# A change to a kernel

A Trainium2 kernel in Tile. Each change is traced through the code before it is run; then its result is given, and at the end why.

## The inputs

From the reference program:

~~~python
D_MODEL = 2048
BATCH = 1
SEQ = 512
DEPTH = 1
ATTN_WIDTH = D_MODEL // 2
ATTN_HEAD_DIM = 128
ATTN_HEADS = ATTN_WIDTH // ATTN_HEAD_DIM
DILATED_BRANCHES = ((128, 1), (512, 4), (2048, 16))
ROPE_THETA = 500000.0
ROPE_DIM = ATTN_HEAD_DIM // 4
HG_WIDTH = D_MODEL - ATTN_WIDTH
HG_EXPAND = 128
HG_HEADS = HG_WIDTH // HG_EXPAND
HG_CHUNK = 64
MIX_WIDTH = ATTN_WIDTH + HG_WIDTH
IN_COLS = 3 * ATTN_WIDTH + 4 * HG_WIDTH
D_FF = 4 * D_MODEL
N_MOD = 6
EPS = 1e-6
kernel_name = 'hybrid_dilated_attn_hgrn2_block'
_drawn_inputs = setup_inputs
def setup_inputs(seed: int = 0) -> dict:
    key = jax.random.key(seed)
    ks = jax.random.split(key, 20)
    f32 = jnp.float32
    nrm = lambda k, shape, scale: jax.random.normal(k, shape, f32) * scale
    gain = lambda k, shape: 1.0 + 0.05 * jax.random.normal(k, shape, f32)
    x = jax.random.normal(ks[0], (BATCH, SEQ, D_MODEL), f32)
    c = jax.random.normal(ks[1], (BATCH, D_MODEL), f32)
    positions = (jnp.arange(SEQ, dtype=jnp.int32)[None, :]
                 + jax.random.randint(ks[2], (BATCH, 1), 0, 4096, dtype=jnp.int32))
    return {
        'x': x,
        'c': c,
        'positions': positions,
        'norm1_w': gain(ks[3], (DEPTH, D_MODEL)),
        'w_ada': nrm(ks[4], (DEPTH, D_MODEL, N_MOD * D_MODEL), 0.5 * D_MODEL ** -0.5),
        'b_ada': nrm(ks[5], (DEPTH, N_MOD * D_MODEL), 0.02),
        'w_in': nrm(ks[6], (DEPTH, D_MODEL, IN_COLS), D_MODEL ** -0.5),
        'q_norm_w': gain(ks[7], (DEPTH, ATTN_HEAD_DIM)),
        'k_norm_w': gain(ks[8], (DEPTH, ATTN_HEAD_DIM)),
        'attn_out_norm_w': gain(ks[9], (DEPTH, ATTN_WIDTH)),
        'hg_lb_logits': nrm(ks[10], (DEPTH + 1, HG_WIDTH), 0.5),
        'hg_norm_w': gain(ks[11], (DEPTH, HG_EXPAND)),
        'w_out': nrm(ks[12], (DEPTH, MIX_WIDTH, D_MODEL), MIX_WIDTH ** -0.5),
        'norm2_w': gain(ks[13], (DEPTH, D_MODEL)),
        'w_ff1': nrm(ks[14], (DEPTH, D_MODEL, D_FF), D_MODEL ** -0.5),
        'w_ff2': nrm(ks[15], (DEPTH, D_FF, D_MODEL), D_FF ** -0.5),
    }
def setup_inputs(seed=0):
    import zlib
    import numpy as np
    out = dict(_drawn_inputs(seed))
    spreads = {}
    factors = {'norm1_w': 4.863,
     'q_norm_w': 8.0,
     'k_norm_w': 8.0,
     'attn_out_norm_w': 31.162,
     'hg_lb_logits': 7.483,
     'hg_norm_w': 7.366,
     'norm2_w': 8.0}
    for name, (base, spread) in spreads.items():
        noise = np.random.default_rng([zlib.crc32(name.encode()), seed]).standard_normal(out[name].shape)
        drawn = base * np.exp(spread * noise) if base else spread * noise
        out[name] = __import__('jax').numpy.asarray(drawn.astype(out[name].dtype))
    for name, factor in factors.items():
        out[name] = (out[name] * factor).astype(out[name].dtype)
    return out
~~~

## The kernel

This version passes the check below. Parts that the changes do not touch are left out, as marked.

~~~python
from contextlib import ExitStack
import concourse.bass as bass
import concourse.tile as tile
from concourse import mybir
from concourse._compat import with_exitstack
from concourse.masks import make_identity
F32 = mybir.dt.float32
F32R = mybir.dt.float32r
I32 = mybir.dt.int32
AF = mybir.ActivationFunctionType
ALU = mybir.AluOpType
AX = mybir.AxisListType
P = 128
D = 2048
S = 512
NK = D // P
NT = S // P
AH = 8
HH = 8
DH = 128
FF = 4 * D
EPS = 1e-6
MAGIC = 12582912.0
# ... lines 24 to 27 left out
NLEV = 6
QS = float(DH) ** -0.5
def _split(nc, pool, src, n=512, eng=None):
    hi = pool.tile([P, 512], F32R, name="whi", tag="whi")[:, 0:n]
    lo = pool.tile([P, 512], F32R, name="wlo", tag="wlo")[:, 0:n]
    nc.scalar.copy(hi, src)
    (eng or nc.vector).tensor_tensor(lo, src, hi.bitcast(F32), op=ALU.subtract)
    return hi, lo
@with_exitstack
def hybrid_block(ctx, tc, x, c, positions, norm1_w, w_ada, b_ada, w_in, q_norm_w, k_norm_w,
                 attn_out_norm_w, hg_lb_logits, hg_norm_w, w_out, norm2_w, w_ff1, w_ff2,
                 lnc, hgmask, inv_freq, out):
    nc = tc.nc
    pe, dve, act, pool = nc.tensor, nc.vector, nc.scalar, nc.gpsimd
    x_t = x[0].rearrange("(t p) d -> p t d", p=P)
    o_t = out[0].rearrange("(t p) d -> p t d", p=P)
# ... lines 44 to 48 left out
    const = ctx.enter_context(tc.tile_pool(name="const", bufs=1))
    pw = ctx.enter_context(ExitStack())
    wr = pw.enter_context(tc.tile_pool(name="wr", bufs=4))
    pa = ctx.enter_context(ExitStack())
    ca = pa.enter_context(tc.tile_pool(name="ca", bufs=1))
    dr = ctx.enter_context(tc.tile_pool(name="dr", bufs=1, space=bass.MemoryType.DRAM))
    ps = ctx.enter_context(tc.tile_pool(name="ps", bufs=4, space=bass.MemoryType.PSUM))
    def bank(name, tag="bg"):
        return ps.tile([P, 512], F32, name=name, tag=tag)
    ident = const.tile([P, P], F32, name="ident")
    make_identity(nc, ident)
    mhalf = const.tile([P, 32], F32, name="mhalf")
    pool.memset(mhalf, -0.5)
    crow = ca.tile([P, P], F32, name="crow", tag="rows")
    nc.sync.dma_start(crow[0:NK], c[0].rearrange("(r p) -> r p", p=P))
    nc.sync.dma_start(crow[NK:2 * NK], norm1_w[0].rearrange("(r p) -> r p", p=P))
    nc.sync.dma_start(crow[2 * NK:P], b_ada[0].rearrange("(r p) -> r p", p=P))
    ps_c = bank("ps_c")
    pe.transpose(ps_c[:, 0:P], crow, ident)
    n1c = const.tile([P, NK], F32, name="n1c")
    dve.tensor_copy(n1c, ps_c[:, NK:2 * NK])
    bcol = const.tile([P, 96], F32, name="bcol")
    dve.tensor_copy(bcol, ps_c[:, 2 * NK:P])
    sc = const.tile([P, NK], F32, name="sc")
    sig_ready = act.activation(sc, ps_c[:, 0:NK], AF.Sigmoid)
    sc_ready = dve.tensor_tensor(sc, ps_c[:, 0:NK], sc, op=ALU.mult)
    rows = ca.tile([P, P], F32, name="rows", tag="rows")
    pool.memset(rows, 0.0)
    posi = ca.tile([NT, P], I32, name="posi")
    pool.dma_start(rows[0:16], norm2_w[0].rearrange("(r p) -> r p", p=P))
    pool.dma_start(rows[16:24], attn_out_norm_w[0].rearrange("(r p) -> r p", p=P))
    pool.dma_start(rows[24:40], hg_lb_logits.rearrange("l (r p) -> (l r) p", p=P))
    pool.dma_start(rows[40:41], hg_norm_w)
    pool.dma_start(posi, positions[0].rearrange("(r p) -> r p", p=P))
    cols = const.tile([P, 48], F32, name="cols")
    n2c, aoc, hgc, posc = cols[:, 0:16], cols[:, 16:24], cols[:, 40:41], cols[:, 44:48]
    rw = ca.tile([P, 2, 32], F32, name="rw")
    wcol = ca.tile([P, 2], F32, name="wcol")
    for i, w in enumerate((q_norm_w, k_norm_w)):
        pool.dma_start(rw[:, i], w[:, 0:32].broadcast_to([P, 32]))
        pool.dma_start(wcol[:, i:i + 1], w.rearrange("o p -> p o"))
    pool.memset(wcol[0:32], 1.0)
    lnc_sb = ca.tile([P, 512], F32, name="lnc_sb")
    pool.dma_start(lnc_sb, lnc)
    hgm = ca.tile([P, NLEV, 32], F32, name="hgm")
    pool.dma_start(hgm, hgmask.rearrange("p (l t) -> p l t", t=32))
    ifq = ca.tile([P, 16], F32, name="ifq")
    pool.dma_start(ifq, inv_freq.broadcast_to([P, 16]))
    def gemv(view, vec, col0, n=512, early=False):
        accs = [(work("acc") if early else gv.tile([P, 512], F32, name="acc"))[:, 0:n] for _ in range(2)]
        nk = 512 // n
        for k0 in range(0, NK, nk):
            raw = spare.pop(0) if early and spare else slot("araw") if early else gv.tile([P, 512], F32, name="araw", bufs=4)
            raw = raw.rearrange("p (k n) -> p k n", n=n)
            nc.sync.dma_start(raw, view[:, k0:k0 + nk, col0:col0 + n])
            for k in range(k0, k0 + nk):
                acc = accs[k % 2]
                if k < 2:
                    dve.tensor_scalar(acc, raw[:, k - k0], vec[:, k:k + 1], None, op0=ALU.mult)
                else:
                    dve.scalar_tensor_tensor(acc, raw[:, k - k0], vec[:, k:k + 1], acc, op0=ALU.mult, op1=ALU.add)
            yield
        gemv.acc = accs
    def run_all(g):
        for _ in g:
            pass
        return gemv.acc
    def to_cols(accs, dst):
        nb = accs[0].shape[1] // P
        parts = 1 if nb == 4 else 2
        if parts == 1:
            dve.tensor_tensor(accs[0], accs[0], accs[1], op=ALU.add)
        yield
        pc = bank("pc")
        for j in range(nb):
            for u in range(parts):
                c = (j * parts + u) * P
                pe.transpose(pc[:, c:c + P], accs[u][:, j * P:(j + 1) * P], ident)
        for j in range(nb):
            c = pc[:, j * parts * P:(j + 1) * parts * P]
            act.activation(c, c, AF.Copy, accum_out=dst[:, j:j + 1])
    g1c = const.tile([P, NK], F32, name="g1c")
    s1c = const.tile([P, NK], F32, name="s1c")
    g2c = const.tile([P, NK], F32, name="g2c")
    s2c = const.tile([P, NK], F32, name="s2c")
    gcol = const.tile([P, NK], F32, name="gcol")
    def mod_cols(kind, b, dst, nw, n=512, early=False):
        for _ in gemv(ada_v, sc, kind * D + b * n, n, early):
            yield
        nb = n // P
        d = dst[:, b * nb:(b + 1) * nb]
        yield from to_cols(gemv.acc, d)
        dve.tensor_tensor(d, d, bcol[:, kind * NK + b * nb:kind * NK + (b + 1) * nb], op=ALU.add)
        if nw is not None:
            mod_cols.last = dve.scalar_tensor_tensor(d, d, 1.0, nw[:, b * nb:(b + 1) * nb], op0=ALU.add, op1=ALU.mult)
        yield
    def mod_rows(kind, dst):
        col = gcol
        for b in range(4):
            yield from mod_cols(kind, b, col, None)
        for _ in range(3):
            yield
        pr = bank("pr")
        pe.transpose(pr[0:NK, 0:P], col, ident)
        row = work("row")
        act.copy(row[0:NK, 0:P], pr[0:NK, 0:P])
        nc.sync.dma_start(dst.rearrange("o (r p) -> (o r) p", p=P), row[0:NK, 0:P])
        yield
    def load_w(view, k0, c0, n=512, eng=None, ahead=True, raws=None):
        with tc.high_priority() if ahead else ExitStack():
            raw = wr.tile([P, 2, n], F32, name="wraw", tag="raw", bufs=4)
            nc.sync.dma_start(raw, view[:, k0:k0 + 2, c0:c0 + n])
            if raws is not None:
                raws[:] = [raw[:, 0], raw[:, 1]]
            return [_split(nc, wr, raw[:, j], n, eng if j else None) for j in range(2)]
    def tok_mm(banks, hi, lo, whi, wlo, first, last):
        for ti in range(NT):
            ts = slice(ti * P, (ti + 1) * P)
            pe.matmul(banks[ti], lhsT=hi[:, ts], rhs=whi, start=first, stop=False)
            pe.matmul(banks[ti], lhsT=hi[:, ts], rhs=wlo, start=False, stop=False)
            pe.matmul(banks[ti], lhsT=lo[:, ts], rhs=whi, start=False, stop=last)
    def ch_mm(banks, hi, lo, whi, wlo, first, last):
        for j in range(len(banks)):
            js = slice(j * P, (j + 1) * P)
            pe.matmul(banks[j], lhsT=whi[:, js], rhs=hi, start=first, stop=False)
            pe.matmul(banks[j], lhsT=whi[:, js], rhs=lo, start=False, stop=False)
            pe.matmul(banks[j], lhsT=wlo[:, js], rhs=hi, start=False, stop=last)
    def rstd_of(dst, ss, n, inv_n):
        dve.tensor_scalar(dst, ss, inv_n, EPS, op0=ALU.mult, op1=ALU.add)
        pool.tensor_tensor(dst, dst, mhalf[:, 0:n], op=ALU.pow)
    io = pa.enter_context(tc.tile_pool(name="io", bufs=30))
    pk = ctx.enter_context(ExitStack())
    gv = pk.enter_context(tc.tile_pool(name="gv", bufs=2))
    wk = pk.enter_context(tc.tile_pool(name="wk", bufs=8))
    atp = pk.enter_context(tc.tile_pool(name="atp", bufs=1))
    sm = pk.enter_context(tc.tile_pool(name="sm", bufs=4))
    edge = ctx.enter_context(tc.tile_pool(name="edge", bufs=1, side="right"))
    edge.tile([P, 24], F32, name="edge_pad")
    ph1 = ctx.enter_context(ExitStack())
    ph0 = ctx.enter_context(ExitStack())
    hp1 = ph1.enter_context(tc.tile_pool(name="hp1", bufs=1, side="right"))
    hp0 = ph0.enter_context(tc.tile_pool(name="hp0", bufs=1, side="right"))
    def slot(name, dt=F32):
        return io.tile([P, 512], dt, name=name, tag="io")
    def work(name, dt=F32):
        return wk.tile([P, 512], dt, name=name, tag="wk")
    def pair(i):
        return [(hp0, hp1)[i % 2].tile([P, S], F32R, name=f"{c}{i}", tag=f"{c}{i}") for c in ("hi", "lo")]
    def split_to(hl, src):
        act.copy(hl[0], src)
        dve.tensor_tensor(hl[1], src, hl[0].bitcast(F32), op=ALU.subtract)
    for i in (*range(0, NK, 2), *range(1, NK, 2)):
        pair(i)
    hhi, hlo, spare = [], [], []
    first_scale = mod_cols(1, 0, g1c, n1c, 256, True)
    for _ in range(8):
        next(first_scale)
    xs = [[slot("xs") for _ in range(4)] for _ in range(NT)]
    ssx = sm.tile([P, NT, 4], F32, name="ssx", bufs=1)
    rx = sm.tile([P, NT], F32, name="rx", bufs=1)
# ... lines 209 to 211 left out
    for q in range(4):
        for ti in range(NT):
            jk = work("jk")
            with tc.issue_after(sc_ready.ins), tc.issue_after(sig_ready.ins):
                if q == 3 and ti % 2:
                    dve.tensor_tensor_reduce(jk, xs[ti][q], xs[ti][q], op0=ALU.mult, op1=ALU.add, scale=1.0, scalar=0.0,
                                             accum_out=ssx[:, ti, q:q + 1])
                else:
                    act.activation(jk, xs[ti][q], AF.Square, accum_out=ssx[:, ti, q:q + 1])
    dve.tensor_reduce(rx, ssx, axis=AX.X, op=ALU.add)
    rstd_of(rx, rx, NT, 1.0 / D)
    run_all(first_scale)
    second_scale = mod_cols(1, 1, g1c, n1c, 256, True)
    spare.extend((hp0, hp1)[k % 2].tile([P, 512], F32, name="araw", tag=f"{c}{k}")
                 for k in range(8, NK) for c in ("hi", "lo"))
    for _ in range(8):
        next(second_scale)
    xnT = []
    for q in range(4):
# ... lines 231 to 235 left out
        for j in range(4):
            pt = bank("ptx")
            for ti in range(NT):
                pe.transpose(pt[:, ti * P:(ti + 1) * P], xs[ti][q][:, j * P:(j + 1) * P], ident)
            t = slot("xnT")
            act.copy(t, pt)
            xnT.append(t)
    def first_groups(c_f, c_q, before, after):
        bt = [bank("prj", tag="mm") for _ in range(4)]
        bc = [bank("prc") for _ in range(2)]
        for k0 in range(0, NK, 2):
            before(k0)
            wt = load_w(win_v, k0, c_f, ahead=False)
            wc = load_w(win_v, k0, c_q, 256, None, ahead=False)
            for j in range(2):
                k = k0 + j
# ... lines 252 to 255 left out
    def scale_block(k0):
        if k0 == 0:
            run_all(second_scale)
        elif k0 < 14:
            run_all(mod_cols(1, k0 // 2 + 1, g1c, n1c, 256, True))
        for k in (k0, k0 + 1):
            scaled(k)
    def shift_start(k0):
        if k0 == 14:
            for _ in range(12):
                bg_step()
    shift_done, behind = set(), []
    def shift_gen(b):
        yield from mod_cols(0, b, s1c, None, 512, True)
        shift_done.add(b)
    def shift_block(k0):
        behind.extend((k0, k0 + 1))
        for _ in range(8):
            bg_step()
        while k0 == NK - 2 and len(shift_done) < 4:
            bg_step()
        for k in [k for k in behind if k // 4 in shift_done]:
            shifted(k)
            behind.remove(k)
    def scaled(k):
        for l, t in zip((hhi, hlo), pair(k)):
            l.append(t)
        act.activation(xnT[k], xnT[k], AF.Copy, scale=g1c[:, k:k + 1])
        act.copy(hhi[k], xnT[k])
        dve.tensor_tensor(hlo[k], xnT[k], hhi[k].bitcast(F32), op=ALU.subtract)
    def shifted(k):
        act.activation(hhi[k], xnT[k], AF.Identity, bias=s1c[:, k:k + 1])
        act.activation(xnT[k], xnT[k], AF.Identity, bias=s1c[:, k:k + 1])
        dve.tensor_tensor(hlo[k], xnT[k], hhi[k].bitcast(F32), op=ALU.subtract)
    bgw = []
    def bg_step():
        while bgw:
            try:
                return next(bgw[0])
            except StopIteration:
                bgw.pop(0)
    tasks = []
    def tick(n=1):
        for _ in range(n):
            while tasks:
                try:
                    next(tasks[0])
                    break
                except StopIteration:
                    tasks.pop(0)
    owed = [0.0]
    def project(c0, mm, rate=1.85, after=None):
        banks = [bank("prj", tag="mm") for _ in range(4)]
        for k0 in range(0, NK, 2):
            for j, (whi, wlo) in enumerate(load_w(win_v, k0, c0, 512, None)):
                k = k0 + j
                mm(banks, hhi[k], hlo[k], whi, wlo, k == 0, k == NK - 1)
                tick()
                owed[0] += rate
# ... lines 315 to 323 left out
    def split_mix():
        if len(mixp) == NK or mix[korder[len(mixp)]] is None:
            return False
        mixp.append(pair(len(mixp)))
        split_to(mixp[-1], mix[korder[len(mixp) - 1]])
        return True
    def split_early(k):
        if k >= 8 and len(mixp) < k - 1:
            split_mix()
    def evac(banks, name):
        ts = []
        for ti in range(NT):
            t = slot(name)
            with tc.high_priority():
                act.copy(t, banks[ti])
            ts.append(t)
        return ts
    def qk_norm(ts, i, rs):
        for ti in range(NT):
            jk = wk.tile([P, 512], F32, name="jk", tag="ev", bufs=2)
            for h in range(4):
                hs = slice(h * DH, (h + 1) * DH)
                act.activation(jk[:, hs], ts[ti][:, hs], AF.Square, accum_out=rs[:, ti, h:h + 1])
            tv = ts[ti].rearrange("p (h d) -> p h d", d=DH)
            x1, x2 = tv[:, :, 0:16], tv[:, :, 16:32]
            r = sm.tile([P, 4, 4, 16], F32, name="rot", bufs=2)
# ... lines 350 to 365 left out
    def qk(c0, name, i):
        ts = evac(project(c0, tok_mm), name)
        rs = sm.tile([P, NT, 4], F32, name=f"rs{i}", bufs=2)
        bgw.insert(0, qk_norm(ts, i, rs))
        return ts if i else (ts, rs)
    def attention(qr, ks, vs):
        qs, rsq = qr
        place = {3: (0, 0), 2: (1, 0), 0: (1, 384), 1: (2, 0)}
        def heads_t(h):
            tT = []
            for i, src in enumerate((qs, ks)):
                pt = bank("ptq")
                for ti in range(NT):
                    pe.transpose(pt[:, ti * P:(ti + 1) * P], src[ti][:, h * DH:(h + 1) * DH], ident)
                t = work("qT")
                act.activation(t, pt, AF.Copy, scale=wcol[:, i:i + 1])
                tT.append(t)
            return tT
        def scores(h, qT, kT):
            lsum = sm.tile([P, NT], F32, name="lsum")
            m = sm.tile([P, NT], F32, name="m")
# ... lines 387 to 416 left out
        def values(h, p_sb, lsum):
            hs = slice(h * DH, (h + 1) * DH)
            po = bank("po")
            for ti in range(NT):
                b, o = place[ti]
                for sj in range(ti + 1):
                    pe.matmul(po[:, ti * P:(ti + 1) * P], lhsT=p_sb[b][:, o + sj * P:o + (sj + 1) * P],
                              rhs=vs[sj][:, hs], start=sj == 0, stop=sj == ti)
            dve.reciprocal(lsum, lsum)
            for ti in range(NT):
                dve.tensor_scalar(qs[ti][:, hs], po[:, ti * P:(ti + 1) * P], lsum[:, ti:ti + 1], None, op0=ALU.mult)
# ... lines 428 to 442 left out
    def attention_out(aos):
        ssa = sm.tile([P, NT, 2], F32, name="ssa", bufs=1)
        ra = sm.tile([P, NT], F32, name="ra", bufs=1)
        for ti in range(NT):
            for u in range(2):
                jk = wk.tile([P, 512], F32, name="jk", tag="ev", bufs=2)
# ... lines 449 to 459 left out
    def to_mix(k, src, hs, wcol):
        pt = bank("ptm")
        for ti in range(NT):
            pe.transpose(pt[:, ti * P:(ti + 1) * P], src[ti][:, hs], ident)
        mix[k] = slot("mix")
        act.activation(mix[k], pt, AF.Identity, scale=wcol)
    at_bufs = []
    def forget(hd, src, f, bias=0.0):
        act.activation(f, src, AF.Sigmoid, bias=bias)
        dve.tensor_scalar(f, f, omlb[:, hd:hd + 1], lb[:, hd:hd + 1], op0=ALU.mult, op1=ALU.add)
    def hgrn_q(ht):
# ... lines 471 to 477 left out
        for q in qs:
            sg = wk.tile([P, 512], F32, name="sg", tag="ev", bufs=2)
# ... lines 480 to 482 left out
        return qs
    def blocks32(dst, lhs, rhs):
        for b in range(16):
            r0 = (b % 4) * 32
            bs = slice(b * 32, b * 32 + 32)
            pe.matmul(dst[r0:r0 + 32, (b // 4) * 32:(b // 4) * 32 + 32], lhsT=lhs[:, bs], rhs=rhs[:, bs],
                      start=True, stop=True)
    def hgrn_head(h, f, q, vs, ss):
        hs = slice(h * DH, (h + 1) * DH)
        AT = at_bufs[h % 2]
        far_sb = atp.tile([P, 6, P], F32, name="far_sb")
# ... lines 494 to 496 left out
        near = sm.tile([P, 4, 32], F32, name="near", bufs=2)
        def level(L):
            with tc.high_priority(offset=400):
                return level_ops(L)
# ... lines 501 to 517 left out
        def masked(src, l0, nl):
            mt = work("mt")[:, 0:nl * P].rearrange("p (l b t) -> p l b t", l=nl, t=32)
            for l in range(nl):
                dve.tensor_tensor(mt[:, l], src[:, l], hgm[:, l0 + l:l0 + l + 1].broadcast_to([P, 4, 32]), op=ALU.mult)
            if nl == 4:
                dve.tensor_tensor(mt[:, 0:2], mt[:, 0:2], mt[:, 2:4], op=ALU.add)
            return mt
# ... lines 525 to 580 left out
        for i, at in enumerate(((0, 1), (2, 3), (0, 2), (0, 3), (1, 2), (1, 3))):
# ... lines 582 to 592 left out
    def hgrn(fs, qs, vs, rs):
        ss = sm.tile([P, 4, NT], F32, name="hss", bufs=2)
        for h in range(4):
            yield from hgrn_head(h, fs[h], qs[h], vs, ss)
        rstd_of(rs.rearrange("p t h -> p (t h)"), ss.rearrange("p t h -> p (t h)"), 16, 1.0 / DH)
    def hg_gate(ht):
# ... lines 599 to 605 left out
        for g in gs:
            sg = wk.tile([P, 512], F32, name="sg", tag="ev", bufs=2)
# ... lines 608 to 610 left out
        return gs
    def hg_out(ht, gs, os_, rs):
        for _ in range(3):
            yield
        for h in range(4):
            hs = slice(h * DH, (h + 1) * DH)
            for ti in range(NT):
                dve.scalar_tensor_tensor(gs[ti][:, hs], os_[h][:, ti * P:(ti + 1) * P], rs[:, h, ti:ti + 1],
                                         gs[ti][:, hs], op0=ALU.mult, op1=ALU.mult)
            yield
            to_mix(8 + ht * 4 + h, gs, hs, hgc)
# ... lines 622 to 624 left out
    gate1 = dr.tile([1, D], F32, name="gate1")
    gate2 = dr.tile([1, D], F32, name="gate2")
# ... lines 627 to 630 left out
    for i in range(2):
        at = ca.tile([P, 4, P], F32, name=f"AT{i}")
        pool.memset(at, 0.0)
        at_bufs.append(at)
    def keep(banks, name, scale=1.0):
        ts = []
        for b in banks:
            t = slot(name)
            act.activation(t, b, AF.Copy, scale=scale)
            ts.append(t)
        return ts
    def shift_through(col0):
        yield from gemv(win_v, s1c, col0, early=col0 < 4096 + 512)
        col = sm.tile([P, 8], F32, name="scol", bufs=2)
        yield from to_cols(gemv.acc, col[:, 0:4])
        for h in range(4):
            if col0 == 3072:
                dve.tensor_scalar(col[:, 4 + h:5 + h], col[:, h:h + 1], QS, None, op0=ALU.mult)
                sg = wk.tile([P, 512], F32, name="sg", tag="ev", bufs=2)
                act.activation(sg, hq0[h], AF.Sigmoid, scale=1.0 / QS, bias=col[:, h:h + 1])
                dve.scalar_tensor_tensor(hq0[h], hq0[h], col[:, 4 + h:5 + h], sg, op0=ALU.add, op1=ALU.mult)
            else:
# ... lines 653 to 659 left out
    with tc.issue_after(mod_cols.last.ins):
        posf = ca.tile([NT, P], F32, name="posf")
        dve.tensor_copy(posf, posi)
        ps_v = bank("ps_v")
        pe.transpose(ps_v[:, 0:P], rows, ident)
        pe.transpose(ps_v[:, P:P + NT], posf, ident[0:NT, 0:NT])
        dve.tensor_copy(cols[:, 0:41], ps_v[:, 0:41])
        dve.tensor_copy(posc, ps_v[:, P:P + NT])
        lbm = ca.tile([P, 8], F32, name="lbm")
        lbe = ca.tile([P, 16], F32, name="lbe")
        lb = ca.tile([P, 8], F32, name="lb")
        omlb = ca.tile([P, 8], F32, name="omlb")
# ... lines 672 to 680 left out
        rot_w = ca.tile([P, 2, 4, NT, 16], F32, name="rot_w")
# ... lines 682 to 709 left out
        for i in range(2):
            for j, (tab, h) in enumerate(((cosT, 0), (sinT, 1), (cosT, 1), (sinT, 0))):
                w = rw[:, i:i + 1, h * 16:(h + 1) * 16].broadcast_to([P, NT, 16])
                pool.tensor_tensor(rot_w[:, i, j], tab, w, op=ALU.mult)
    bt, bc = first_groups(4096 + 512, 3072 + 256, lambda k0: None, shift_block)
    f1 = keep(bt, "f")
    hq0 += keep(bc, "gq", QS)
    later.insert(0, shift_through(4096 + 512))
    ordered = ctx.enter_context(ExitStack())
    ordered.enter_context(tc.manual_schedule(engines={mybir.EngineType.PE}))
    hrs = [sm.tile([P, 4, NT], F32, name=f"hrs{i}", bufs=1) for i in range(2)]
# ... lines 721 to 743 left out
    def project_out(q, rate, after):
        banks = [bank("prj", tag="bg" if q % 2 and i < 2 else "mm") for i in range(4)]
        for i0 in range(0, NK, 2):
            for j, (whi, wlo) in enumerate(load_w(wout_v, korder[i0], q * 512)):
                i = i0 + j
                while q == 0 and len(mixp) <= i:
# ... lines 750 to 761 left out
    def nothing(i):
        pass
    banks = project_out(0, 0, nothing)
# ... lines 765 to 768 left out
    up = pw.enter_context(tc.tile_pool(name="up", bufs=1))
    xr = pw.enter_context(tc.tile_pool(name="xr", bufs=4))
    up_ = ctx.enter_context(ExitStack())
    gp = up_.enter_context(tc.tile_pool(name="gp", bufs=1))
    x1p = up_.enter_context(tc.tile_pool(name="x1p", bufs=1))
    gv = up_.enter_context(tc.tile_pool(name="gv2", bufs=2))
    wk = gv
    gate1_bc = gp.tile([P, D], F32, name="gate1_bc", tag="gate")
# ... lines 777 to 780 left out
    x1 = [[x1p.tile([P, 512], F32, name=f"x1_{ti}_{q}") for q in range(4)] for ti in range(NT)]
    x1d = dr.tile([S, D], F32, name="x1d").rearrange("(t p) d -> p t d", p=P)
    ss2 = const.tile([P, NT, 4], F32, name="ss2")
    r2 = const.tile([P, NT], F32, name="r2")
    uT = [up.tile([P, S], F32, name=f"u{k}") for k in range(NK)]
    h2 = [None] * NK
    def x1_transposed(q, tag):
        yield
        yield
        for j in range(4):
            k = q * 4 + j
            pt = bank("pt2", tag=tag)
            for ti in range(NT):
                pe.transpose(pt[:, ti * P:(ti + 1) * P], x1[ti][q][:, j * P:(j + 1) * P], ident)
            act.activation(uT[k], pt, AF.Copy, scale=g2c[:, k:k + 1])
            yield
    def u_split(k):
        if k < 12:
            h2[k] = pair(k)
            split_to(h2[k], uT[k])
    def residual(q, banks):
        qs_ = slice(q * 512, (q + 1) * 512)
        with tc.high_priority():
            for ti in (2, 3, 0, 1) if q % 2 else range(NT):
                act.copy(x1[ti][q], banks[ti])
        for ti in range(NT):
            t = x1[ti][q]
            dve.tensor_tensor(t, t, gate1_bc[:, qs_], op=ALU.mult)
            dve.tensor_tensor(t, t, xin[ti], op=ALU.add)
            act.activation(xin[ti], t, AF.Square, accum_out=ss2[:, ti, q:q + 1])
            pool.dma_start(x1d[:, ti, qs_], t)
    for q in range(4):
        xin = []
        for ti in range(NT):
            t = xr.tile([P, 512], F32, name="xin", tag="x")
# ... lines 816 to 819 left out
        residual(q, banks)
        tasks.append(x1_transposed(q, "bg" if q < 3 else "mm"))
    while bgw:
        bg_step()
    dve.tensor_reduce(r2, ss2, axis=AX.X, op=ALU.add)
    rstd_of(r2, r2, NT, 1.0 / D)
    def first_hidden():
        banks = [bank("f1") for _ in range(4)]
        accs = [gv.tile([P, 512], F32, name="acc") for _ in range(2)]
        rbc = gv.tile([P, 512], F32, name="rbc", bufs=1)
        raws = []
        for k0 in range(0, NK, 2):
            for j, (whi, wlo) in enumerate(load_w(ff1_v, k0, 0, 512, None, raws=raws)):
                k = k0 + j
                if k >= 12:
# ... lines 835 to 837 left out
                if k < 2:
                    dve.tensor_scalar(accs[k], raws[j], s2c[:, k:k + 1], None, op0=ALU.mult)
                else:
                    dve.scalar_tensor_tensor(accs[k % 2], raws[j], s2c[:, k:k + 1], accs[k % 2], op0=ALU.mult, op1=ALU.add)
                if 2 <= k < 8:
                    tick()
                if k == 8:
                    pr = bank("prow", tag="mm")
                    for ti in range(NT):
                        pe.transpose(pr[:, ti * P:(ti + 1) * P], r2[:, ti:ti + 1].broadcast_to([P, P]), ident)
                    act.copy(rbc, pr)
                if k >= 8:
                    for i in range((k - 8) * 2, (k - 8) * 2 + 2):
                        if i <= k:
                            h2_finish(i, rbc)
        bias = sm2
        run_all(to_cols(accs, bias))
        for j in range(4):
            r = xr.tile([P, 512], F32, name="relu", tag="x")
            dve.tensor_tensor(r, banks[j], rbc, op=ALU.mult)
            act.activation(r, r, AF.Relu, bias=bias[:, j:j + 1])
            yield r
    def h2_finish(k, rbc):
        dve.tensor_tensor(uT[k], uT[k], rbc, op=ALU.mult)
        act.activation(h2[k][0], uT[k], AF.Identity, bias=s2c[:, k:k + 1])
        act.activation(uT[k], uT[k], AF.Identity, bias=s2c[:, k:k + 1])
        dve.tensor_tensor(h2[k][1], uT[k], h2[k][0].bitcast(F32), op=ALU.subtract)
    def hidden(g):
        banks = [bank("f1", tag="mm" if g % 2 else "bg") for _ in range(4)]
        for k0 in range(0, NK, 2):
            for j, (whi, wlo) in enumerate(load_w(ff1_v, k0, g * 512)):
                k = k0 + j
                ch_mm(banks, *h2[k], whi, wlo, k == 0, k == NK - 1)
                if 2 <= k < 14:
                    tick()
        for j in range(4):
            r = xr.tile([P, 512], F32, name="relu", tag="x")
            act.activation(r, banks[j], AF.Relu)
            yield r
    NG = FF // 512
    FORMS = 7
    PLAIN = 4
    KG = 4
    def forms_in_dram(name, n, forms=FORMS):
        return [dr.tile([n * forms * P, 512], F32, name=f"{name}_{c}d").rearrange("(g i p) n -> g i p n", i=forms, p=P)
                for c in ("hi", "lo")]
    fparts, hparts = forms_in_dram("f", NG), forms_in_dram("h", KG, 8)
    def split_out(fs, a, b, stage, in_place, dst):
        hi = stage()[:, 0:b - a]
        lo = fs[:, a:b].bitcast(F32R) if in_place else stage()[:, 0:b - a]
        act.copy(hi, fs[:, a:b])
        dve.tensor_tensor(lo, fs[:, a:b], hi.bitcast(F32), op=ALU.subtract)
        for d, t in zip(dst, (hi, lo)):
            pool.dma_start(d.rearrange("i p n -> p i n"), t.rearrange("p i a t -> p i (a t)").bitcast(F32))
    def make_forms(fs, dst, g, stage, in_place=False):
        a21, a11, a22, a12, s1, s2, s4 = (fs[:, i] for i in range(FORMS))
        dve.tensor_tensor(s1, a21, a22, op=ALU.add)
        dve.tensor_tensor(a21, a11, a21, op=ALU.subtract)
        dve.tensor_tensor(s2, s1, a11, op=ALU.subtract)
        dve.tensor_tensor(s4, a12, s2, op=ALU.subtract)
        yield
        for a, b in ((0, 2), (2, 4), (4, 6), (6, 7)):
            split_out(fs, a, b, stage, in_place, [d[g, a:b] for d in dst])
            yield
    def block(fs, j):
        return fs[:, j % 2 * 2:j % 2 * 2 + 2, j // 2]
    def halves(t):
        return t.rearrange("p (s t) -> p s t", t=256)
    def plain_forms():
        return stg.tile([P, FORMS, 2, 256], F32, name="fs", bufs=1)
    def plain_stage():
        return stg.tile([P, 2, 2, 256], F32R, name="part", bufs=5)
    def input_forms(u):
        xf = stg.tile([P, 4, 2, 256], F32, name="xf", bufs=1)
        s1, s2, s4, s3 = (xf[:, i] for i in range(4))
        for a in range(2):
            ev, od = (halves(uT[4 * u + 2 * a + e]) for e in range(2))
            a21, a11, a22, a12 = ev[:, 0], ev[:, 1], od[:, 0], od[:, 1]
            dve.tensor_tensor(s1[:, a], a21, a22, op=ALU.add)
            dve.tensor_tensor(s3[:, a], a11, a21, op=ALU.subtract)
            dve.tensor_tensor(s2[:, a], s1[:, a], a11, op=ALU.subtract)
            dve.tensor_tensor(s4[:, a], a12, s2[:, a], op=ALU.subtract)
            for d, t in zip(hparts, h2[4 * u + 2 * a]):
                pool.dma_start(d[u, 1, :, a * 256:(a + 1) * 256], t[:, 256:512].bitcast(F32))
        yield
        for a in (0, 2):
            split_out(xf, a, a + 2, plain_stage, False, [d[u, 4 + a:6 + a] for d in hparts])
            yield
    sm2 = const.tile([P, 4], F32, name="f1bias")
    st_ = ctx.enter_context(ExitStack())
    for g in range(PLAIN):
        rs = list(hidden(g) if g else first_hidden())
        if g == 0:
            up_.close()
            stg = st_.enter_context(tc.tile_pool(name="stg", bufs=1, reuse_waits="tile"))
        fs = plain_forms()
        for j, r in enumerate(rs):
            dve.tensor_tensor(block(fs, j), halves(r), halves(r), op=ALU.mult)
        for _ in make_forms(fs, fparts, g, plain_stage):
            pass
        if g == 0:
            tasks.extend(input_forms(u) for u in range(KG))
    while tasks:
        tick()
    st_.close()
    pw.close()
    ph0.close()
    s_ = {}
    pools = {}
    for n, b in (("raw12", 4), ("spl3", 1), ("s15", 1), ("raw22", 4), ("spl1", 1), ("spl2", 1), ("s67", 1), ("raw21", 4),
                 ("fs2", 1), ("stA", 3), ("raw11", 4), ("spl0", 1), ("stB", 1), ("fp", 4)):
        pools[n] = ctx.enter_context(tc.tile_pool(name=n, bufs=b, reuse_waits="tile"))
        if n[0:2] in ("s1", "s6"):
            for i in n[1:3]:
                for t in range(2):
                    s_[int(i), t] = pools[n].tile([P, 512], F32, name=f"s{i}{t}")
# ... lines 954 to 957 left out
    NC = NG // KG
    def operand(src, c, i):
        if src is hparts and i in (4, 2):
            half = slice(256, 512) if i == 2 else slice(0, 256)
            return [[[h2[4 * u + 2 * a + 1][j][:, half] for a in range(2)] for u in range(KG)] for j in range(2)]
        out_ = [[], []]
        for h in range(0, KG, 2):
            for o, d, n in zip(out_, src, "hl"):
                t = pools["fp"].tile([P, 2, 2, 256], F32R, name=f"F{n}")
                g = KG * c + h
                slot_ = (hslot_of if src is hparts else slot_of)[i]
                pool.dma_start(t.rearrange("p g a t -> p g (a t)").bitcast(F32),
                               d[g:g + 2, slot_].rearrange("g p n -> p g n"))
                o.extend([t[:, u, a] for a in range(2)] for u in range(2))
        return out_
    def weights(view, g0, c0, order):
        w = {}
        second = ((1, 1), (0, 1)) if order[1] == 3 else ((0, 1), (1, 1))
        with tc.high_priority():
            for e, n in ((0, 0), *second, (1, 0)):
                for u in range(KG):
                    w[u, e, n] = raw = pools[f"raw{e + 1}{n + 1}"].tile([P, 2, 512], F32, name="raw2")
                    nc.sync.dma_start(raw, view[:, g0 + u, e, :, c0 + n * 512:c0 + (n + 1) * 512])
        return w
    split_done, cast_done = [], []
    def sum_of(dst, a, b, first):
        with tc.issue_after(split_done[7].ins) if first else ExitStack():
            dve.tensor_tensor(dst, a, b, op=ALU.subtract)
    def part(i, u, w, first):
        b11, b12, b21, b22 = (w[u, e, n] for e in range(2) for n in range(2))
        if i == 5:
            sum_of(b11, b12, b11, first)
        if i == 6:
            sum_of(b11, b22, b11, first)
# ... lines 992 to 996 left out
        hi = pools[f"spl{u}"].tile([P, 2, 512], F32R, name="vhi")
        lo = pools[f"spl{u}"].tile([P, 2, 512], F32R, name="vlo")
        cast_done.append(act.copy(hi, src))
        split_done.append(dve.tensor_tensor(lo, src, hi.bitcast(F32), op=ALU.subtract))
        return hi, lo
    def product(i, src, c, w, tag, by_tile, first, early):
        banks = [bank("f2", tag=tag) for _ in range(2)]
        fh, fl = operand(src, c, i)
        def mm(u, whi, wlo, ts_):
            for a in range(2):
                for t in ts_:
                    ts = slice(t * P, (t + 1) * P)
                    first, end = u + a == 0, u + a == KG
                    pe.matmul(banks[t], lhsT=fh[u][a][:, ts], rhs=whi[:, a], start=first, stop=False)
                    pe.matmul(banks[t], lhsT=fh[u][a][:, ts], rhs=wlo[:, a], start=False, stop=False)
                    pe.matmul(banks[t], lhsT=fl[u][a][:, ts], rhs=whi[:, a], start=False, stop=end)
        if by_tile:
            ws = [part(i, u, w, first) for u in range(KG)]
            for t in range(2):
                for u in range(KG):
                    mm(u, *ws[u], (t,))
        else:
            for u in range(KG):
                with tc.high_priority() if early else ExitStack():
                    ws = part(i, u, w, first)
                mm(u, *ws, range(2))
                if u == KG - 1 or src is hparts:
                    tick()
        return banks
    staged = [0]
    def stage():
        staged[0] += 1
        return pools["stB" if staged[0] % 4 == 0 else "stA"].tile([P, 2, 2, 256], F32R, name="part2")
    def turn(b, n, cs):
        fs = pools["fs2"].tile([P, FORMS, 2, 256], F32, name="fs2")
        for j in (0, 2, 1, 3):
            pt = bank("pt3")
            for ti in range(NT):
                pe.transpose(pt[:, ti * P:(ti + 1) * P], cs[((5, 7), (6, 1))[ti // 2][1 - n]][ti % 2][:, j * P:(j + 1) * P],
                             ident)
            act.activation(block(fs, j), halves(pt), AF.Relu)
            if j >= 2:
                v = fs[:, (j - 2) * 2:(j - 2) * 2 + 2]
                act.activation(v, v, AF.Square)
        yield
        yield from make_forms(fs, fparts, 2 * b + n, stage, True)
    def combine(i, t, b, cs, third):
        s1, s5, s6, s7 = (cs[j][t] for j in (1, 5, 6, 7))
        if i in (1, 5):
            act.copy(cs[i][t], b)
        if i == 6:
            dve.tensor_tensor(s6, s1, b, op=ALU.add)
        if i == 7:
            dve.tensor_tensor(s7, s6, b, op=ALU.add)
            dve.tensor_tensor(s6, s6, s5, op=ALU.add)
            dve.tensor_tensor(s5, s5, s7, op=ALU.add)
            if third:
                dve.tensor_tensor(s6, s6, third[t], op=ALU.add)
        if i == 3 and not third:
            dve.tensor_tensor(s6, s6, b, op=ALU.add)
        if i == 4:
            dve.tensor_tensor(s7, s7, b, op=ALU.subtract)
        if i == 2:
            dve.tensor_tensor(s1, s1, b, op=ALU.add)
    def turned(*a):
        tasks.append(turn(*a))
        while len(tasks) > 1:
            tick()
        tick()
    def after(cs):
        return {1: cs[5], 5: cs[6], 6: cs[1], 7: cs[7]}
    cs = {i: [s_[i, t] for t in range(2)] for i in (1, 5, 6, 7)}
    for b in range(PLAIN // 2, NG // 2):
        first = b == PLAIN // 2
        w = weights(ff1_s, 0, b * 1024, first_order if first else order)
        third = None
        if not first:
            before, cs = cs, after(cs)
        for j, i in enumerate(first_order if first else order):
            banks = product(i, hparts, 0, w, "bg" if first and j < 2 else "mm", False, first, first and j < 2)
            if first and i == 3:
                third = banks
# ... lines 1079 to 1088 left out
    late = ctx.enter_context(tc.tile_pool(name="late", bufs=1, side="right", reuse_waits="tile"))
    accs7 = {(i, t): late.tile([P, 512], F32, name=f"a{i}{t}") for i in (3, 4, 2) for t in range(2)}
# ... lines 1091 to 1093 left out
    sums = {(r, n, t): late.tile([P, 512], F32, name=f"d{r}{n}{t}") for r in range(2) for n in range(2) for t in range(2)}
    gates = []
    def gated(y, q, r, n, t):
        d = sums[r, n, t]
        dve.tensor_tensor(y, y, gates[q][:, n], op=ALU.mult)
        dve.tensor_tensor(d, d, y, op=ALU.add)
    def place(q, r, n, t):
        return slice(2 - 2 * r + t, 3 - 2 * r + t), slice(q * 1024 + n * 512, q * 1024 + (n + 1) * 512)
    def residual_in(q):
        if not gates:
            t = pools["fs2"].tile([P, FORMS, 2, 256], F32, name="gate2", tag="fs2")
            gates.extend(t[:, 2 * i:2 * i + 2].rearrange("p i a t -> p i (a t)") for i in range(2))
        act.dma_start(gates[q], gate2[:, q * 1024:(q + 1) * 1024].rearrange("o (n c) -> o n c", n=2)
                      .broadcast_to([P, 2, 512]))
        for (r, n, t), d in sums.items():
            ti, cs = place(q, r, n, t)
            act.dma_start(d, x1d[:, ti, cs].rearrange("p o n -> p (o n)"))
    def store(q, r, n, t):
        ti, cs = place(q, r, n, t)
        nc.sync.dma_start(o_t[:, ti, cs].rearrange("p o n -> p (o n)"), sums[r, n, t])
    def finish(q, i, t, b):
        A = {j: accs7[j, t] for j in order}
        if i != 2:
            dve.tensor_tensor(A[i], A[i], b, op=ALU.add)
        if i == 1:
            dve.tensor_tensor(A[2], A[2], A[1], op=ALU.add)
            gated(A[2], q, 0, 0, t)
        if i == 6:
            dve.tensor_tensor(A[6], A[6], A[1], op=ALU.add)
        if i == 7:
            dve.tensor_tensor(A[7], A[7], A[6], op=ALU.add)
            dve.tensor_tensor(A[6], A[6], A[5], op=ALU.add)
            dve.tensor_tensor(A[5], A[5], A[7], op=ALU.add)
            gated(A[5], q, 1, 1, t)
            store(q, 1, 1, t)
        if i == 3:
            dve.tensor_tensor(A[3], A[3], A[6], op=ALU.add)
            gated(A[3], q, 0, 1, t)
            store(q, 0, 1, t)
        if i == 4:
            dve.tensor_tensor(A[4], A[7], A[4], op=ALU.subtract)
            gated(A[4], q, 1, 0, t)
            store(q, 1, 0, t)
        if i == 2:
            dve.tensor_tensor(A[1], b, gates[q][:, 0], op=ALU.mult)
            dve.tensor_tensor(sums[0, 0, t], sums[0, 0, t], A[1], op=ALU.add)
            store(q, 0, 0, t)
    for q in range(2):
        for c in range(NC):
            w = weights(ff2_s, c * KG, q * 1024, order)
            for j, i in enumerate(order):
                banks = product(i, fparts, c, w, "mm", i == 2 and c == NC - 1, False, False)
                if q + c == 0 and i == 5:
                    turned(NG // 2 - 1, 0, cs)
                for t in range(2):
                    if c == 0:
                        act.copy(accs7[i, t], banks[t])
                    elif c < NC - 1:
                        dve.tensor_tensor(accs7[i, t], accs7[i, t], banks[t], op=ALU.add)
                    else:
                        finish(q, i, t, banks[t])
            if c == 1:
                with tc.issue_after(cast_done[-1].ins):
                    residual_in(q)
    ordered.close()
_INS = ['x', 'c', 'positions', 'norm1_w', 'w_ada', 'b_ada', 'w_in', 'q_norm_w', 'k_norm_w', 'attn_out_norm_w',
        'hg_lb_logits', 'hg_norm_w', 'w_out', 'norm2_w', 'w_ff1', 'w_ff2']
_OUTS = [((1, S, D), 'float32')]
def _constants():
    import numpy as np
    t = np.arange(P)[:, None]
# ... lines 1165 to 1180 left out
    return {"lnc": lnc, "hgmask": np.tile(m, (4, 1)), "inv_freq": inv}
def _program(arrays):
    import concourse.bacc as bacc
    nc = bacc.Bacc("TRN2", target_bir_lowering=False, num_devices=1)
    args = [nc.dram_tensor(n, a.shape, mybir.dt.from_np(a.dtype), kind="ExternalInput").ap()
            for n, a in arrays.items()]
    args.append(nc.dram_tensor("out_0_dram", _OUTS[0][0], F32, kind="ExternalOutput").ap())
    with tile.TileContext(nc, schedule_with_timeline_sim=True) as tc:
        hybrid_block(tc, *args)
    return nc
def kernel(**inputs):
    import numpy as np
    from concourse.bass_utils import run_bass_kernel_spmd
    arrays = {f"in_{n}_dram": np.ascontiguousarray(inputs[n]) for n in _INS}
    arrays.update({f"in_{n}_dram": np.ascontiguousarray(a) for n, a in _constants().items()})
    nc = _program(arrays)
    r = run_bass_kernel_spmd(nc, [arrays], core_ids=[0])
    return r.results[0]["out_0_dram"]
~~~

## The check

Each version is built for the chip and then run in the instruction-level simulator with its race detector on. The run must end, and the outputs must be finite and agree with the reference within bounds. A version can fail by a data race, a semaphore race, a deadlock, NaN or inf, wrong values, a read of memory that it has not written, or a refusal by the build. The simulator fills memory that was never written with NaN and refuses most reads of bytes that still belong to an earlier tile. Tile gives a tile its slot at its first write; tiles of one tag take their slots in the order in which the code first writes them, while other ready work may be reordered; a deadlock over slots is found when the kernel is built.

## Change 1, to the kernel above

~~~diff
--- before.py
+++ after.py
@@ -853,10 +853,8 @@
         bias = sm2
         run_all(to_cols(accs, bias))
         for j in range(4):
-            r = xr.tile([P, 512], F32, name="relu", tag="x")
-            dve.tensor_tensor(r, banks[j], rbc, op=ALU.mult)
-            act.activation(r, r, AF.Relu, bias=bias[:, j:j + 1])
-            yield r
+            dve.tensor_tensor(banks[j], banks[j], rbc, op=ALU.mult)
+            yield banks[j], bias[:, j:j + 1]
     def h2_finish(k, rbc):
         dve.tensor_tensor(uT[k], uT[k], rbc, op=ALU.mult)
         act.activation(h2[k][0], uT[k], AF.Identity, bias=s2c[:, k:k + 1])
@@ -871,9 +869,7 @@
                 if 2 <= k < 14:
                     tick()
         for j in range(4):
-            r = xr.tile([P, 512], F32, name="relu", tag="x")
-            act.activation(r, banks[j], AF.Relu)
-            yield r
+            yield banks[j], 0.0
     NG = FF // 512
     FORMS = 7
     PLAIN = 4
@@ -882,14 +878,15 @@
         return [dr.tile([n * forms * P, 512], F32, name=f"{name}_{c}d").rearrange("(g i p) n -> g i p n", i=forms, p=P)
                 for c in ("hi", "lo")]
     fparts, hparts = forms_in_dram("f", NG), forms_in_dram("h", KG, 8)
-    def split_out(fs, a, b, stage, in_place, dst):
+    def split_out(fs, a, b, stage, in_place, dst, behind=None):
         hi = stage()[:, 0:b - a]
         lo = fs[:, a:b].bitcast(F32R) if in_place else stage()[:, 0:b - a]
         act.copy(hi, fs[:, a:b])
         dve.tensor_tensor(lo, fs[:, a:b], hi.bitcast(F32), op=ALU.subtract)
-        for d, t in zip(dst, (hi, lo)):
-            pool.dma_start(d.rearrange("i p n -> p i n"), t.rearrange("p i a t -> p i (a t)").bitcast(F32))
-    def make_forms(fs, dst, g, stage, in_place=False):
+        with tc.issue_after(behind[-1].ins) if behind else ExitStack():
+            for d, t in zip(dst, (hi, lo)):
+                pool.dma_start(d.rearrange("i p n -> p i n"), t.rearrange("p i a t -> p i (a t)").bitcast(F32))
+    def make_forms(fs, dst, g, stage, in_place=False, behind=None):
         a21, a11, a22, a12, s1, s2, s4 = (fs[:, i] for i in range(FORMS))
         dve.tensor_tensor(s1, a21, a22, op=ALU.add)
         dve.tensor_tensor(a21, a11, a21, op=ALU.subtract)
@@ -897,12 +894,18 @@
         dve.tensor_tensor(s4, a12, s2, op=ALU.subtract)
         yield
         for a, b in ((0, 2), (2, 4), (4, 6), (6, 7)):
-            split_out(fs, a, b, stage, in_place, [d[g, a:b] for d in dst])
+            split_out(fs, a, b, stage, in_place, [d[g, a:b] for d in dst], behind)
             yield
     def block(fs, j):
         return fs[:, j % 2 * 2:j % 2 * 2 + 2, j // 2]
     def halves(t):
         return t.rearrange("p (s t) -> p s t", t=256)
+    def squared(fs, banks):
+        for j in (0, 2, 1, 3):
+            act.activation(block(fs, j), halves(banks[j][0]), AF.Relu, bias=banks[j][1])
+            if j in (2, 3):
+                v = fs[:, (j - 2) * 2:(j - 2) * 2 + 2]
+                act.activation(v, v, AF.Square)
     def plain_forms():
         return stg.tile([P, FORMS, 2, 256], F32, name="fs", bufs=1)
     def plain_stage():
@@ -931,8 +934,7 @@
             up_.close()
             stg = st_.enter_context(tc.tile_pool(name="stg", bufs=1, reuse_waits="tile"))
         fs = plain_forms()
-        for j, r in enumerate(rs):
-            dve.tensor_tensor(block(fs, j), halves(r), halves(r), op=ALU.mult)
+        squared(fs, rs)
         for _ in make_forms(fs, fparts, g, plain_stage):
             pass
         if g == 0:
@@ -966,8 +968,8 @@
                 t = pools["fp"].tile([P, 2, 2, 256], F32R, name=f"F{n}")
                 g = KG * c + h
                 slot_ = (hslot_of if src is hparts else slot_of)[i]
-                pool.dma_start(t.rearrange("p g a t -> p g (a t)").bitcast(F32),
-                               d[g:g + 2, slot_].rearrange("g p n -> p g n"))
+                loads.append(pool.dma_start(t.rearrange("p g a t -> p g (a t)").bitcast(F32),
+                                            d[g:g + 2, slot_].rearrange("g p n -> p g n")))
                 o.extend([t[:, u, a] for a in range(2)] for u in range(2))
         return out_
     def weights(view, g0, c0, order):
@@ -979,7 +981,7 @@
                     w[u, e, n] = raw = pools[f"raw{e + 1}{n + 1}"].tile([P, 2, 512], F32, name="raw2")
                     nc.sync.dma_start(raw, view[:, g0 + u, e, :, c0 + n * 512:c0 + (n + 1) * 512])
         return w
-    split_done, cast_done = [], []
+    split_done, cast_done, loads = [], [], []
     def sum_of(dst, a, b, first):
         with tc.issue_after(split_done[7].ins) if first else ExitStack():
             dve.tensor_tensor(dst, a, b, op=ALU.subtract)
@@ -1029,17 +1031,16 @@
         return pools["stB" if staged[0] % 4 == 0 else "stA"].tile([P, 2, 2, 256], F32R, name="part2")
     def turn(b, n, cs):
         fs = pools["fs2"].tile([P, FORMS, 2, 256], F32, name="fs2")
+        banks = [None] * 4
         for j in (0, 2, 1, 3):
             pt = bank("pt3")
             for ti in range(NT):
                 pe.transpose(pt[:, ti * P:(ti + 1) * P], cs[((5, 7), (6, 1))[ti // 2][1 - n]][ti % 2][:, j * P:(j + 1) * P],
                              ident)
-            act.activation(block(fs, j), halves(pt), AF.Relu)
-            if j >= 2:
-                v = fs[:, (j - 2) * 2:(j - 2) * 2 + 2]
-                act.activation(v, v, AF.Square)
-        yield
-        yield from make_forms(fs, fparts, 2 * b + n, stage, True)
+            banks[j] = pt, 0.0
+        squared(fs, banks)
+        yield
+        yield from make_forms(fs, fparts, 2 * b + n, stage, True, loads if 2 * b + n == NG - 2 else None)
     def combine(i, t, b, cs, third):
         s1, s5, s6, s7 = (cs[j][t] for j in (1, 5, 6, 7))
         if i in (1, 5):
~~~

### Trace

**Step 1. The hunks in order.**
- `first_hidden`: no `r` tile from `xr`. The product with `rbc` goes in place into `banks[j]` (PSUM), and the generator yields `banks[j], bias[:, j:j + 1]`.
- `hidden`: the ScalarE Relu into `r` is gone. It yields `banks[j], 0.0`.
- `split_out` and `make_forms`: a new `behind` puts the two Pool stores after `behind[-1]`.
- New `squared(fs, banks)`: Relu with bias from PSUM into `block(fs, j)`, then Square in place.
- PLAIN loop: `squared(fs, rs)` replaces the VectorE square.
- `operand` and `split_done, cast_done, loads`: the Pool loads are appended to a list.
- `turn`: four `pt3` banks are filled first, then `squared`; `behind` is `loads` for group `NG - 2`.

**Step 2. Indices in `squared`.** `block(fs, j)` is `fs[:, j % 2 * 2:j % 2 * 2 + 2, j // 2]`. Here j=0 writes forms 0:2, half 0; j=2 writes forms 0:2, half 1; then `v = fs[:, 0:2]` is squared. j=1 and j=3 write forms 2:4, halves 0 and 1; then `v = fs[:, 2:4]`. Each half is written before its square, once. The old loop squared `r` after Relu, so the arithmetic is the same. `halves` of a [128, 512] bank gives [128, 2, 256], matching the destination. This closes.

**Step 3. Operand legality.** `dve.tensor_tensor(banks[j], banks[j], rbc, op=ALU.mult)` has one PSUM input and one SBUF input (`rbc` comes from `gv`) and a 4-byte PSUM output. The Trainium skill's page on PSUM allows at most one PSUM tensor input and 4-byte writes for VectorE, so this is legal. The ScalarE read of PSUM with a [128, 1] SBUF bias is legal too.

**Step 4. PSUM slots in group 0.** `ps` has `bufs=4`, and `bank(name, tag="bg")` allocates [128, 512] F32, 2048 bytes, one bank. Two tags, `bg` and `mm`, take 4 + 4 = 8 banks, all of PSUM. `first_hidden` runs `banks = [bank("f1") for _ in range(4)]`, so the four f1 tiles take every `bg` slot. The accumulation runs from k=0 to k=15; the matmul lines are partly left out, but the later read of `banks[j]` needs their result. At k=8, `pr = bank("prow", tag="mm")` deliberately uses the other tag.

After the loop comes `run_all(to_cols(accs, bias))`. `accs[0].shape[1]` is 512, so `nb` is 4 and `parts` is 1. Then `pc = bank("pc")` is a fifth `bg` tile, and its first write is the PE transpose of `accs[0][:, 0:128]`. Does a slot come free for it?

**Step 5. Release before the change.** The last access to `banks[0]` was `dve.tensor_tensor(r, banks[j], rbc, op=ALU.mult)`, writing to an SBUF tile. It needed the matmuls and `rbc`, neither of which needs `pc`. So f1 bank 0 was released without the bias, `pc` took its slot, the accumulations filled `bias`, and only the Relu on `r` waited for that. The `r` tiles were in `xr`, whose four buffers held all four without involving PSUM.

**Step 6. Release after the change.** Now `banks[0]` is multiplied in place and yielded. Its last access is in `squared`:
`act.activation(block(fs, j), halves(banks[j][0]), AF.Relu, bias=banks[j][1])`.
For j=0 `banks[j][1]` is `bias[:, 0:1]`, a column of `sm2`. Its writer is `act.activation(c, c, AF.Copy, accum_out=dst[:, j:j + 1])` in `to_cols`, where `c` is a slice of `pc`. The same holds for j=2 (column 2), j=1 (column 1) and j=3 (column 3).

The chain is therefore:
- the first transpose into `pc` needs a `bg` slot, held by f1 banks 0 to 3;
- f1 bank j is released only after its Relu in `squared`;
- that Relu needs `bias[:, j]`;
- that column needs the ScalarE pass over `pc`, which needs the transposes.

That is a closed cycle through all four slots, with no alternative member.

**Step 7. Can anything open the cycle?** Could `pc` be first written before an f1 bank? Tiles of one tag are first written in code order, and f1 comes first; also PE is under `manual_schedule`, so the matmuls precede the transposes. Could `pc` come from `mm`? `to_cols` passes no tag and the diff leaves it alone. Could the task ticks free an f1 bank? They write `pt2` banks and `uT` only; `x1_transposed` for q=3 even takes `mm`. Could the bias be read from an older value in `sm2`? The read follows the write in code, so it depends on it. No line opens the cycle. It depends on no left-out line: the allocations, the bias and the release are all printed.

**Step 8. Groups 1 to 3.** `hidden(g)` uses `mm`, `bg`, `mm`, and the Relu takes bias 0.0, which has no `pc` behind it. Bank j is released after its own Relu. If group 0 could run, these would drain.

**Step 9. `turn`.** Four `pt3` tiles in `bg` are transposed in the order 0, 2, 1, 3 and then read by `squared` with a constant bias. No fifth bank is needed before their release, so four slots suffice. `banks[j] = pt, 0.0` is filled for all j before the call, leaving no `None`.

**Step 10. `loads` and `behind`.** `operand` runs only after `split_done, cast_done, loads = [], [], []` is bound, since `product` first calls it later. `2 * b + n == NG - 2` means 14, so b=7, n=0, called by `turned(NG // 2 - 1, 0, cs)` inside q=0, c=0, after `product` has called `operand(fparts, 0, i)`. The list is not empty. Those loads read groups `KG * c + h` with c=0, that is 0 to 3, not group 14, so a store of 14 behind them does not precede a value they need. The edge is on the Pool queue and points to an instruction traced earlier. No second cycle appears in the printed lines.

**Step 11. Weighing.** The index, operand and `loads` changes hold. The in-place bank in `first_hidden` ties all four `bg` slots to a bias whose computation needs a fifth `bg` tile. This holds on every schedule and precedes any numeric result. The forecast is a slot deadlock, to be found when the kernel is built.

Verdict before the run: it deadlocks (chance of passing: 2 in 100).

### Result

The version deadlocked.

~~~text
DeadlockException: Deadlock detected!
Tile pc_10990 (needed by I-10991, InstMatmult from kernel.py::126) is waiting for a slot of tag 'bg' of pool 'ps' (bufs=4); all of that tag's slots are held by f1_10584, f1_10585, f1_10586, f1_10587.
Tile whi_11137 (needed by I-11139, InstTensorCopy from kernel.py::33) is waiting for a slot of tag 'whi' (without tag= or offset=, a tile's tag is its name) of pool 'wr' (bufs=4); all of that tag's slots are held by whi_11050, whi_11054, whi_11084, whi_11088.
Tile wraw_11340 (needed by I-11341, InstDMACopy from kernel.py::160) is waiting for a slot of tag 'raw' of pool 'wr' (bufs=4); all of that tag's slots are held by wraw_11135, wraw_11188, wraw_11234, wraw_11287.
If the tiles on a line above must be live at the same time, raise bufs= for their tag or give some of them another tag.
  line 1197, in kernel: nc = _program(arrays)
  line 1189, in _program: with tile.TileContext(nc, schedule_with_timeline_sim=True) as tc:
~~~

## Trying a fix

Step 6 of the trace found this cycle: pc_10990 is the fifth tile of tag 'bg', whose 4 slots f1_10584 to f1_10587 hold until their Relu reads the bias. The whi and wraw lines follow from it. The bias transposes need a slot outside 'bg'.

~~~diff
--- before.py
+++ after.py
@@ -114,5 +114,5 @@
             pass
         return gemv.acc
-    def to_cols(accs, dst):
+    def to_cols(accs, dst, tag="bg"):
         nb = accs[0].shape[1] // P
         parts = 1 if nb == 4 else 2
@@ -120,5 +120,5 @@
             dve.tensor_tensor(accs[0], accs[0], accs[1], op=ALU.add)
         yield
-        pc = bank("pc")
+        pc = bank("pc", tag=tag)
         for j in range(nb):
             for u in range(parts):
@@ -852,5 +852,5 @@
                             h2_finish(i, rbc)
         bias = sm2
-        run_all(to_cols(accs, bias))
+        run_all(to_cols(accs, bias, "mm"))
         for j in range(4):
             dve.tensor_tensor(banks[j], banks[j], rbc, op=ALU.mult)
~~~

In group 0 `pc` now takes an `mm` slot. `prow` frees its own after the copy to `rbc`, and `hidden(1)` asks for `mm` later, so the bias no longer waits for an f1 bank. PSUM stays at 4 + 4 banks, and other callers keep `bg`. The remaining risk is a hidden fault in `turn`, which now holds four `bg` banks, or in the Pool edges from `loads`, whose surroundings are partly left out. A pass is likely. Chance of passing: 87 in 100.

The patched version passed the check.

The run confirms that a `pc` outside `bg` lets the kernel build and agree with the reference; the patched version was not run on a chip. The patch cures the cycle and keeps the whole change. `pc` had no tag of its own before either: it shared `bg`, and in group 0 it now shares the `mm` slots with `prow` and `hidden(1)`. The product in `first_hidden` could instead go back to an `xr` tile, at the price of that line of the change; that form was not run.

## Why change 1 failed

Tile frees a slot only after the last access of the tile that holds it, and a tag's next tile gets that slot only then. So the tiles that hold all of a tag's slots must not all wait, through their last readers, for a later tile of that tag: at least one of them has to be released without it. The slot count comes from the declaration of `ps`. Before the change the `rbc` product went to the `xr` tile `r`, so each bank's last reader needed no bias.

On a chip. The build stops while the instructions are being ordered, so no program exists and nothing reaches a chip.

The trace in hindsight. Steps 4 to 7 decided it, and they hold. Step 10 looks at the loads of one moment: `behind[-1]` is read when `split_out` runs, on ticks after the one in `turned`, so the last load there need not be of groups 0 to 3, and the printed code does not give `order`. The pass of the patched version, which keeps `behind`, shows that this edge makes no deadlock in the build; it also bears out the four-bank `turn` of step 9 and the groups of step 8.

To carry over. When a change gives a tile a new last reader, as here by keeping a result in its PSUM bank, list what that reader waits for, directly or through other tiles. Check whether any of that needs a further tile of the same tag while every slot of the tag is held by a tile that waits in the same way.
